# A change to a kernel

A Trainium2 kernel in raw Bass. Each change is traced through the code before it is run; then its result is given, and at the end why.

## The inputs

From the reference program:

~~~python
D_MODEL = 1024
BATCH = 1
SEQ = 512
DEPTH = 1
D_MIX = D_MODEL
D_POOL = D_MIX // 2
POOL_WINDOWS = (2, 4, 8, 16)
N_POOL_GROUPS = len(POOL_WINDOWS)
POOL_GROUP = D_POOL // N_POOL_GROUPS
D_SSM = D_MIX - D_POOL
SSM_GROUP = 16
N_SSM_GROUPS = D_SSM // SSM_GROUP
SSM_STATE = 64
N_DIR = 2
DT_MIN = 0.001
DT_MAX = 0.1
N_EXPERT_GROUPS = 4
EXPERTS_PER_GROUP = 8
TOP_K_IN_GROUP = 2
D_EXPERT = D_MODEL // 4
D_PLE = 256
RMS_EPS = 1e-6
kernel_name = 'hymba_pool_s5_hmoe_block'
F32 = jnp.float32
~~~

The reference program's inputs, by name, type and shape:

~~~text
x: float32 [1, 512, 1024]
p: float32 [1, 1, 512, 256]
g_mix: float32 [1, 1024]
w_in: float32 [1, 1024, 1024]
pool_w: float32 [1, 4, 128, 128]
pool_scale: float32 [1, 512]
ssm_a_re: float32 [1, 2, 32, 64]
ssm_a_im: float32 [1, 2, 32, 64]
ssm_log_dt: float32 [1, 2, 32]
ssm_b_re: float32 [1, 2, 32, 64, 16]
ssm_b_im: float32 [1, 2, 32, 64, 16]
ssm_c_re: float32 [1, 2, 32, 16, 64]
ssm_c_im: float32 [1, 2, 32, 16, 64]
ssm_d: float32 [1, 512]
glu_w: float32 [1, 512, 512]
glu_b: float32 [1, 512]
w_out: float32 [1, 1024, 1024]
g_ffn: float32 [1, 1024]
router_grp_w: float32 [1, 1024, 4]
router_grp_b: float32 [1, 4]
router_exp_w: float32 [1, 4, 1024, 8]
router_exp_b: float32 [1, 4, 8]
exp_w_gate: float32 [1, 4, 8, 1024, 256]
exp_w_up: float32 [1, 4, 8, 1024, 256]
exp_w_down: float32 [1, 4, 8, 256, 1024]
g_ple: float32 [1, 1024]
ple_gate_w: float32 [1, 1024, 1024]
ple_gate_b: float32 [1, 1024]
ple_proj_w: float32 [1, 256, 1024]
g_final: float32 [1024]
~~~

## The kernel

This version passes the check below. Parts that the changes do not touch are left out, as marked.

~~~python
from contextlib import ExitStack
import concourse.bass as bass
import numpy as np
from concourse import mybir
ALU = mybir.AluOpType
ACT = mybir.ActivationFunctionType
AX = mybir.AxisListType
F32 = mybir.dt.float32
I32 = mybir.dt.int32
P = 128
T = 512
DM = 1024
NT = T // P
KC = DM // P
DP = 512
WINDOWS = (2, 4, 8, 16)
PAD = 8
PW_ = T + 2 * PAD
G = 32
CH = 16
NS = 64
L = 8
NCH = T // L
GB = 8
NB = G // GB
# ... lines 26 to 31 left out
CAP = 64
# ... lines 33 to 45 left out
def constants():
    ident = np.eye(P, dtype=np.float32)
# ... lines 48 to 60 left out
    half = (np.arange(P) // CAP).astype(np.float32)[:, None]
# ... lines 62 to 64 left out
C_ID, C_TRI, C_ONE, C_EDGE, C_NUM, C_LOW, C_PAIR, C_HALF, C_PLACE, C_END = (
    0, 128, 256, 384, 448, 480, 488, 496, 497, 625)
def at(t, parts, off, dims):
    p0, p1 = parts
    width = t.shape[1]
    return bass.AP(t, p0 * width + off, [[width, p1 - p0]] + [list(d) for d in dims])
def dr(a, off, dims):
    return bass.AP(a.tensor, off, [list(d) for d in dims])
def least(eng, sem, value):
    if isinstance(value, int) and value <= 0:
        return
    eng.wait_ge(sem, value)
class Chain:
    def __init__(self, eng, sem):
        self.eng, self.sem, self.n = eng, sem, 0
    def do(self, ins):
        ins.then_inc(self.sem, 1)
        self.n += 1
        return self.n
    def settle(self):
        self.eng.wait_ge(self.sem, self.n)
def build(nc, A, out):
    ctx = ExitStack()
    with ctx:
        def sb(name, width, dt=F32):
            return ctx.enter_context(nc.sbuf_tensor(name, [P, width], dt))
        def sem(name):
            return ctx.enter_context(nc.semaphore(name))
        def scratch(name, shape, dt=F32):
            return nc.dram_tensor(name, shape, dt, kind="Internal").ap()
        ALL = (0, P)
        FWD, BWD = (0, NS), (NS, P)
        ring = sb("ring", 12 * PIECE)
        h = sb("h", NT * DM)
        big = sb("big", KC * DM)
        ut = sb("ut", KC * T)
        moe = sb("moe", 6144)
        zbuf = sb("zbuf", NB * T + 4 * PW_)
        cst = sb("cst", C_END)
        rw = sb("rw", KC * (NG + NE))
        vec = sb("vec", 24 + 28)
# ... lines 106 to 117 left out
        vrow = sb("vrow", P)
        bank = [ctx.enter_context(nc.psum_tensor(f"bank{k}", [P, 512], F32)) for k in range(8)]
        V_MIX, V_FFN, V_PLE, V_POOL, V_D, V_GLU, V_FB = 0, 8, 36, 24, 28, 32, 44
# ... lines 121 to 126 left out
        R_U = 9216
        R_BB, R_BBI = R_U + 2048, R_U + 2048 + 528
        R_CL = R_BB + 1056
        R_W = R_CL + 1024
        R_T = R_W + 2048
# ... lines 132 to 142 left out
        R_LAM = R_X
        R_BRAW = R_X + 2560
        assert R_TMP + 1152 <= R_X and R_X + 65 * 64 <= 12 * PIECE
        B_KB, KB = 0, 48
        M_WT, M_XO, M_XN = 0, 0, 0
        M_PT, M_PW = 4096, 4096 + 2 * PW_
        M_XT, M_SG, M_HT, M_Y, M_XG = 0, 2048, 2304, 2560, 4096
        Z_SSM, Z_POOL = 0, NB * T
# ... lines 151 to 160 left out
            q += n
        assert q <= 4096
        z_d = scratch("z_d", [P, G * NCH])
        k_d = scratch("k_d", [G * CH, 15 * CH])
# ... lines 165 to 175 stand in the diff
        half_in, x1_done = sem("half_in"), sem("x1_done")
        cmb_ps = sem("cmb_ps")
        dve_step, pool_step = sem("dve_step"), sem("pool_step")
        ss_done, rms_root, rstd_done, turned_ps, ut_done = (
            sem(n) for n in ("ss_done", "rms_root", "rstd_done", "turned_ps", "ut_done"))
        xn_done, ld_winb = sem("xn_done"), sem("ld_winb")
# ... lines 182 to 195 stand in the diff
            sem(n) for n in ("scan_a", "scan_b", "xo_fwd", "xo_bwd", "y_ps", "y_even", "y_odd", "yt_ps"))
        yd_done, zg_done, glu_ps, gate_done, cat_done, wo1_ps, h_done = (
            sem(n) for n in ("yd_done", "zg_done", "glu_ps", "gate_done", "cat_done", "wo1_ps", "h_done"))
        v_done, log_ps, logit_sb = sem("v_done"), sem("log_ps"), sem("logit_sb")
# ... lines 200 to 215 left out
        ident = at(cst, ALL, C_ID, [[1, P]])
        ident32 = at(cst, (0, 32), C_ID, [[1, 32]])
        B_PIN, B_TMP, B_WT = 2, 3, 4
        E_BANK = (6, 6, 6, 4)
        PS_A2, PS_T1, PS_T2 = 0, 4 * G, 6 * G
        K_BANK = (2, 1, 6, 7, 4, 5)
        Y_BANK, A_BANK, P_BANK = (0, 1, 2, 4), (5, 6, 7), (2, 4, 2, 4)
        YT_BANK, G_BANK = (3, 0, 5, 1), (2, 4, 7, 6)
        XO_CUT = (0, 12, 24, 36, 48, 58, NCH)
        ZP_ORDER, M_ORDER = (3, 2, 1, 0), (0, 2, 1, 3)
# ... lines 226 to 231 stand in the diff
        ROOT3 = tuple(NT + t + 1 for t in range(NT))
        ROOT4 = tuple(2 * NT + t + 1 for t in range(NT))
        ORDER = [(0, 0), (0, 1)] + [x for e in range(NE - 1) for x in ((e + 1, 0), (e + 1, 1), (e, 2))] + [(NE - 1, 2)]
# ... lines 235 to 240 left out
        def place(e, k):
            i = SPOT[ORDER.index((e, k))]
            return ((ring, i * PIECE) if i < 12 else (big, (i - 12) * PIECE) if i < 16 else
                    (zbuf, (i - 16) * PIECE) if i < 18 else (h, (i - 18) * PIECE) if i < 20 else (ut, (i - 20) * PIECE))
# ... lines 245 to 265 left out
        def load_piece(eng, e, k, to, done):
            w = (wg_d, wu_d, wd_d)[k]
            eng.dma_start(at(to[0], ALL, to[1], [[1, PIECE]]),
                          w[e].rearrange("(p j) f -> p (j f)", p=P)).then_inc(done, 16)
# ... lines 270 to 278 left out
        def _(sp):
            for t in range(NT):
                sp.dma_start(at(h, ALL, t * DM, [[1, DM]]), x_d[t * P:(t + 1) * P, :]).then_inc(ld_x[t], 16)
                if t == 1:
                    sp.dma_start(cst[:, :], A["consts"]).then_inc(ld_c, 16)
            for j, done in ((0, ld_win0), (KC // 2, ld_winb)):
                sp.dma_start(at(big, ALL, j * DP, [[DP, KC // 2], [1, DP]]),
                             dr(A["w_in"], DP + j * P * DM, [[DM, P], [P * DM, KC // 2], [1, DP]])).then_inc(done, 16)
            for n, name in enumerate(("ssm_b_re", "ssm_b_im")):
                for d in range(2):
                    sp.dma_start(at(ring, (d * NS, d * NS + NS), R_BRAW + n * G * CH, [[CH, G], [1, CH]]),
                                 dr(A[name], d * G * NS * CH, [[CH, NS], [NS * CH, G], [1, CH]])
                                 ).then_inc(ld_b, 16)
            for n, name in enumerate(("ssm_c_re", "ssm_c_im")):
                for d in range(2):
                    sp.dma_start(at(ring, ALL, R_CRAW + n * 4 * P + d * NS, [[P, NB], [1, NS]]),
                                 dr(A[name], d * G * CH * NS, [[NS, P], [GB * CH * NS, NB], [1, NS]])
# ... lines 296 to 305 stand in the diff
            sp.dma_start(at(moe, ALL, M_PW, [[P, 4], [1, P]]),
                         dr(A["pool_w"], 0, [[P, P], [P * P, 4], [1, P]])).then_inc(ld_poolw, 16)
            sp.dma_start(at(rw, ALL, 0, [[NG + NE, KC], [1, NG]]),
                         dr(A["router_grp_w"], 0, [[NG, P], [P * NG, KC], [1, NG]])).then_inc(ld_poolw, 16)
            for g in range(NG):
                sp.dma_start(at(rw, ALL, NG + g * NEG, [[NG + NE, KC], [1, NEG]]),
                             dr(A["router_exp_w"], g * DM * NEG, [[NEG, P], [P * NEG, KC], [1, NEG]])
                             ).then_inc(ld_poolw, 16)
            sp.dma_start(at(rbias, ALL, 0, [[1, NG]]), dr(A["router_grp_b"], 0, [[0, P], [1, NG]])
                         ).then_inc(ld_poolw, 16)
            sp.dma_start(at(rbias, ALL, NG, [[1, NE]]), dr(A["router_exp_b"], 0, [[0, P], [1, NE]])
                         ).then_inc(ld_poolw, 16)
            for m in range(NB):
                sp.wait_ge(zs_done, m + 1)
                for g in range(GB):
                    sp.dma_start(dr(z_d, (m * GB + g) * NCH, [[G * NCH, CH], [CH * G * NCH, L], [1, NCH]]),
                                 at(zbuf, (CH * g, CH * g + CH), Z_SSM + m * T, [[NCH, L], [1, NCH]])
                                 ).then_inc(zs_stored, 16)
                sp.wait_ge(zs_stored, 16 * GB * (m + 1))
# ... lines 325 to 333 stand in the diff
                    p0 = hh * NS + row
                    sp.dma_start(dr(k_d, hh * 16 * CH * 15 * CH + lag * CH,
                                    [[15 * CH, CH], [CH * 15 * CH, 16], [1, n * CH]]),
                                 at(ring, (p0, p0 + CH), R_K + slot * CH, [[9 * CH, 16], [1, n * CH]])
                                 ).then_inc(k_stored, 16)
            sp.wait_ge(k_stored, 16 * 6)
            sp.wait_ge(cw_built, NB)
            for s in range(L):
                sp.dma_start(at(ring, (CH * s, CH * s + CH), R_T, [[P, G], [1, P]]),
                             dr(k_d, (L - 1 - s) * CH, [[15 * CH, CH], [CH * 15 * CH, G], [1, P]])
                             ).then_inc(toep_ready, 16)
# ... lines 345 to 351 stand in the diff
            weights(sp, 17)
            sp.wait_ge(y_ps, NB)
            for p in range(4):
# ... lines 355 to 375 left out
            for p in range(NPIECE, 3 * NE):
                e, k = ORDER[AFTER[p]]
                if AFTER[p] == 34:
                    sp.wait_ge(gu_ps, 12)
                    sp.dma_start(at(ring, ALL, E_PIN, [[DPLE, NT], [1, DPLE]]),
                                 dr(A["p"], 0, [[DPLE, P], [P * DPLE, NT], [1, DPLE]])).then_inc(ld_ppw, 16)
                    sp.dma_start(at(ring, ALL, E_PPW, [[DM, 2], [1, DM]]),
                                 dr(A["ple_proj_w"], 0, [[DM, P], [P * DM, 2], [1, DM]])).then_inc(ld_ppw, 16)
# ... lines 384 to 397 left out
            def load_gate(half, first, n, done):
                sp.dma_start(at(ring, ALL, E_WPLE[half] + first * 512, [[512, n], [1, 512]]),
                             dr(A["ple_gate_w"], first * P * DM + half * 512, [[DM, P], [P * DM, n], [1, 512]])
                             ).then_inc(done, 16)
            def load_pairs(t):
                sp.dma_start(at(big, ALL, t * 2 * DM, [[1, 2 * DM]]),
                             dr(pairs_d, t * P * 2 * DM, [[2 * DM, P], [1, 2 * DM]])).then_inc(ld_pairs[t], 16)
            sp.wait_ge(gu_ps, NE - 5)
            sp.wait_ge(dn_ps, NE - 6)
            sp.dma_start(at(h, ALL, 0, [[DM, NT], [1, DM]]),
                         dr(v_d, 0, [[DM, P], [P * DM, NT], [1, DM]])).then_inc(h_back, 16)
# ... lines 409 to 420 left out
            sp.dma_start(at(moe, ALL, M_BP, [[1, DM]]),
                         dr(A["ple_gate_b"], 0, [[0, P], [1, DM]])).then_inc(ld_fin, 16)
            sp.dma_start(at(moe, ALL, M_GF, [[1, DM]]),
                         dr(A["g_final"], 0, [[0, P], [1, DM]])).then_inc(ld_fin, 16)
# ... lines 425 to 435 left out
        def _(act):
            def copy(o, i, signal):
                act.activation(o, i, ACT.Copy).then_inc(signal, 1)
            def mean_root(src, junk, ss, t, done):
                act.activation(junk, src, ACT.Square, accum_out=at(small, ALL, ss + t, [[1, 1]])).then_inc(done, 1)
            def warm(k, function=ACT.Sqrt):
                act.activation(at(small, ALL, S_WARM + k, [[1, 1]]), at(small, ALL, S_EPS, [[1, 1]]), function)
# ... lines 443 to 449 stand in the diff
            act.dma_start(at(ring, (0, G), R_LAM, [[NS, 2], [1, NS]]),
                          dr(A["ssm_a_re"], 0, [[NS, G], [G * NS, 2], [1, NS]])).then_inc(ld_dt, 16)
            act.dma_start(at(ring, (0, G), R_LAM + P, [[NS, 2], [1, NS]]),
                          dr(A["ssm_a_im"], 0, [[NS, G], [G * NS, 2], [1, NS]])).then_inc(ld_small, 16)
# ... lines 454 to 458 left out
            def x_root(t):
                act.wait_ge(ss_done, t + 1)
                act.activation(at(small, ALL, S_RS + t, [[1, 1]]), at(small, ALL, S_SS + t, [[1, 1]]), ACT.Sqrt,
                               bias=at(small, ALL, S_EPS, [[1, 1]]), scale=1.0 / DM).then_inc(rms_root, 1)
# ... lines 463 to 473 left out
            for d in range(2):
                act.activation(at(ring, (0, G), R_LAM + 4 * P + d * NS, [[1, NS]]),
                               at(ring, (0, G), R_LAM + d * NS, [[1, NS]]), ACT.Exp,
                               scale=at(ring, (0, G), R_LAM + 2 * P + 2 + d, [[1, 1]])).then_inc(early, 1)
            warm(2, ACT.Sin)
            for j in range(KC):
                act.wait_ge(turned_ps, j + 1)
                take(j, V_MIX)
                if j == 2:
                    act.wait_ge(lam_red, 1)
                    act.activation(lam(8), lam(7), ACT.Sin).then_inc(lam_sin, 1)
                    act.activation(lam(9), lam(7), ACT.Sin, scale=0.5).then_inc(lam_sin, 1)
            def zs_out(m):
                act.wait_ge(win_ps, m + 1)
                copy(at(zbuf, ALL, Z_SSM + m * T, [[1, NCH], [NCH, L]]),
                     at(bank[m % 2], ALL, 0, [[L, NCH], [1, L]]), zs_done)
            zs_out(0)
            act.wait_ge(pow_done, 1)
            for ri in range(2):
                pw = R_PW + ri * 9 * G
                copy(at(bank[B_PIN], FWD, ri * L * G, [[G, L], [1, G]]),
                     at(ring, FWD, pw + 7 * G, [[-G, L], [1, G]]), pin_done)
                copy(at(bank[B_PIN], BWD, ri * L * G, [[1, L * G]]), at(ring, BWD, pw, [[1, L * G]]), pin_done)
            act.wait_ge(c_ps, 2)
            act.activation(at(ring, ALL, R_CL, [[1, 512]]), bank[4][:, :], ACT.Copy).then_inc(c_done, 1)
            act.activation(at(ring, ALL, R_CL + 512, [[1, 512]]), bank[5][:, :], ACT.Copy, scale=-1.0
                           ).then_inc(c_done, 1)
            act.activation(at(vec, ALL, V_POOL, [[1, 28]]), bank[6][:, 0:28], ACT.Copy).then_inc(c_done, 1)
# ... lines 502 to 508 stand in the diff
            def e_out(b):
                act.wait_ge(e_ps, b + 1)
                src = bank[E_BANK[b]]
                copy(at(ring, FWD, R_X + 64 + b * GB, [[1, GB], [64, NCH]]),
# ... lines 513 to 518 stand in the diff
            def xo_out(c):
                a, b = XO_CUT[c:c + 2]
                act.wait_ge(scan_b, b - 2)
                copy(at(moe, FWD, M_XO + a, [[NCH, 2 * G], [1, b - a]]),
                     at(ring, FWD, R_X + 64 * a, [[1, 2 * G], [64, b - a]]), xo_fwd)
                if b < NCH:
                    copy(at(moe, BWD, M_XO + NCH - b, [[NCH, 2 * G], [1, b - a]]),
                         at(ring, BWD, R_X + 64 * (b - 1), [[1, 2 * G], [-64, b - a]]), xo_bwd)
            zs_out(1)
            wt_out(0, 0)
            zs_out(2)
            wt_out(0, 1)
# ... lines 531 to 546 stand in the diff
            for k in range(6):
                n = 3 * 9 * CH if k < 5 else 9 * CH
                act.wait_ge(k_ps, k + 1)
                copy(at(ring, ALL, R_K + k * 27 * CH, [[1, n]]), bank[K_BANK[k]][:, 0:n], k_done)
            def a_out(i):
                m = ZP_ORDER[i]
# ... lines 553 to 562 stand in the diff
                act.wait_ge(wo0_ps, n + 1)
                least(act, wo0_done, n - 1)
                copy(at(moe, ALL, M_PT + (n % 2) * 512, [[1, 512]]), bank[A_BANK[n % 3]][:, :], wo0_sb)
            wo0_out(0)
# ... lines 567 to 575 left out
            for b in (0, 2):
                act.wait_ge(y_ps, b + 1)
# ... lines 578 to 590 left out
            def scaled_rows(t):
# ... lines 592 to 594 left out
                act.activation(hv, hv, ACT.Copy, scale=at(small, ALL, S_RS2 + t, [[1, 1]])).then_inc(v_done, 1)
            for t in range(NA):
# ... lines 597 to 599 left out
                act.activation(at(small, ALL, S_ROOT2 + t, [[1, 1]]), at(small, ALL, S_SS2 + t, [[1, 1]]), ACT.Sqrt,
                               bias=at(small, ALL, S_EPS, [[1, 1]]), scale=1.0 / DM).then_inc(rms_root, 1)
# ... lines 602 to 609 left out
            act.activation(at(small, ALL, S_ROOT2 + t, [[1, 1]]), at(small, ALL, S_SS2 + t, [[1, 1]]), ACT.Sqrt,
                           bias=at(small, ALL, S_HALF, [[1, 1]]), scale=1.0 / DM).then_inc(rms_root, 1)
# ... lines 612 to 668 left out
            def root(ss, rs, junk, t, count):
                mean_root(at(h, ALL, t * DM, [[1, DM]]), at(ring, ALL, junk + t * DM, [[1, DM]]), ss, t, ss_done)
                act.wait_ge(ss_done, NT + count)
                act.activation(at(small, ALL, rs + t, [[1, 1]]), at(small, ALL, ss + t, [[1, 1]]), ACT.Sqrt,
                               bias=at(small, ALL, S_EPS, [[1, 1]]), scale=1.0 / DM).then_inc(rms_root, 1)
# ... lines 674 to 683 left out
            def square_half(n, col):
                act.wait_ge(gated, n + 1)
                act.activation(at(ring, ALL, E_SG + n * 512, [[1, 512]]), at(h, ALL, n * 512, [[1, 512]]), ACT.Square,
                               accum_out=at(small, ALL, col, [[1, 1]])).then_inc(ss_done, 1)
# ... lines 688 to 703 left out
            act.activation(at(small, ALL, S_RS4 + NT - 1, [[1, 1]]), at(small, ALL, S_SS4 + NT - 1, [[1, 1]]), ACT.Sqrt,
                           bias=at(small, ALL, S_HALF, [[1, 1]]), scale=1.0 / DM).then_inc(rms_root, 1)
        @block.vector
        def _(dve):
# ... lines 708 to 710 left out
            def seq(ins):
                own.do(ins)
                own.settle()
# ... lines 714 to 733 left out
            dve.wait_ge(ld_small, 16)
# ... lines 735 to 761 left out
            def grid(off, dims):
                return at(ring, ALL, off, dims)
# ... lines 764 to 792 left out
            dve.wait_ge(ld_b, 64)
# ... lines 794 to 805 left out
            def e_out(b):
                dve.wait_ge(e_ps, b + 1)
                src = bank[E_BANK[b] + 1]
                dve.tensor_copy(at(ring, FWD, R_X + 64 + G + b * GB, [[1, GB], [64, NCH]]),
                                at(src, FWD, 0, [[NCH, GB], [1, NCH]])).then_inc(e_done, 1)
                dve.tensor_copy(at(ring, BWD, R_X + 64 * NCH + G + b * GB, [[1, GB], [-64, NCH]]),
                                at(src, BWD, 0, [[NCH, GB], [1, NCH]])).then_inc(e_done, 1)
            dve.wait_ge(pin_done, 4)
            for b in range(NB):
                for hb in range(2):
# ... lines 816 to 828 left out
                    own.settle()
                    own.do(tt(w_r, w_r, tmp, ALU.subtract))
                    own.do(tt(w_i, pw_r, b_i, ALU.mult))
                    own.settle()
# ... lines 833 to 836 left out
                    e_out(0)
            e_out(1)
            own.do(dve.memset(grid(R_X, [[1, 64]]), 0.0))
# ... lines 840 to 853 stand in the diff
            lanes = bank[B_TMP]
            a_re2, a_im2 = at(lanes, ALL, PS_A2, [[G, 2], [1, G]]), at(lanes, ALL, PS_A2 + 2 * G, [[G, 2], [1, G]])
            t1, t2 = at(lanes, ALL, PS_T1, [[G, 2], [1, G]]), at(lanes, ALL, PS_T2, [[G, 2], [1, G]])
            def scan_step(n):
                prev, new = R_X + n * 64 + 64, R_X + n * 64 + 128
                tt(t1, a_re2, grid(prev, [[G, 2], [1, G]]), ALU.mult).then_inc(scan_a, 1)
                tt(t2, a_im2, grid(prev, [[G, 2], [1, G]]), ALU.mult).then_inc(scan_a, 1)
                dve.wait_ge(scan_a, n * 3 + 1)
                tt(grid(new, [[1, 2 * G]]), grid(new, [[1, 2 * G]]), at(lanes, ALL, PS_T1, [[1, 2 * G]]),
                   ALU.add).then_inc(scan_a, 1)
                dve.wait_ge(scan_a, n * 3 + 3)
                tt(grid(new, [[G, 2], [1, G]]), grid(new, [[G, 2], [1, G]]),
# ... lines 866 to 870 left out
            dve.tensor_copy(at(moe, BWD, M_XO + NCH - b, [[NCH, 2 * G], [1, b - a]]),
                            at(ring, BWD, R_X + 64 * (b - 1), [[1, 2 * G], [-64, b - a]])).then_inc(xo_bwd, 1)
            for b in (1, 3):
                dve.wait_ge(y_ps, b + 1)
# ... lines 875 to 879 left out
            for m in range(NB):
                dve.wait_ge(gate_done, m + 1)
                tt(at(ut, ALL, (4 + m) * T, [[1, L], [L, NCH]]), at(ring, ALL, R_ZG + m * T, [[NCH, L], [1, NCH]]),
                   at(ring, ALL, R_YC + m * T, [[NCH, L], [1, NCH]]), ALU.mult).then_inc(cat_done, 1)
# ... lines 884 to 892 left out
            def turned(t):
                least(dve, log_ps, t - 1)
                for n in range(2):
                    dve.wait_ge(turned_ps, KC + 1 + (t if t < NA else NA + n))
                    tt(at(moe, ALL, M_XG + t % 2 * DM + n * 512, [[P, 4], [1, P]]),
                       at(bank[H_BANK[t] + n], ALL, 0, [[P, 4], [1, P]]),
                       at(vec, ALL, V_FB + 4 * n, [[1, 4], [0, P]]), ALU.mult).then_inc(ut_done, 1)
# ... lines 900 to 913 left out
            dve.wait_ge(ld_poolw, 16 * 8)
# ... lines 915 to 1027 left out
            def x_out(k, signal, rows=0, gain=V_FFN):
                for n in range(2):
                    if rows:
                        dve.wait_ge(xT_ps, rows - 1 + n)
                    tt(at(moe, ALL, M_XT + k * DM + n * 512, [[P, 4], [1, P]]), at(bank[n * 6], ALL, 0, [[P, 4], [1, P]]),
                       at(vec, ALL, gain + 4 * n, [[1, 4], [0, P]]), ALU.mult).then_inc(signal, 1)
# ... lines 1034 to 1039 left out
            def tokens(o, table, done):
                dve.tensor_scalar(o, table, 1, None, ALU.logical_shift_right).then_inc(done, 1)
            def half_rows(o, table, done):
                dve.tensor_scalar(o, table, 2.0, cv(C_HALF, [[1, 1]]), ALU.mult, ALU.add).then_inc(done, 1)
# ... lines 1044 to 1048 left out
            def hidden(src, signal):
                for j in range(2):
                    tt(at(vrow, (j * CAP, j * CAP + CAP), 0, [[1, P]]), at(moe, (0, CAP), M_SG + j, [[2, P]]),
                       at(src, (CAP, P), j, [[2, P]]), ALU.mult).then_inc(signal, 1)
# ... lines 1053 to 1059 left out
            def step(e):
# ... lines 1061 to 1140 left out
            def turned_g_ple(t):
                for n in range(2):
                    dve.wait_ge(turned_ps, KC + 1 + NT + 2 * t + n + 1)
                    tt(at(ut, ALL, 4 * n * T + t * P, [[T, 4], [1, P]]), at(bank[2 * t + n], ALL, 0, [[P, 4], [1, P]]),
                       at(vec, ALL, V_PLE + 4 * n, [[1, 4], [0, P]]), ALU.mult).then_inc(ut_done, 1)
# ... lines 1146 to 1168 left out
            dve.wait_ge(ld_fin, 32)
# ... lines 1170 to 1191 left out
        def _(pool):
            own = Chain(pool, pool_step)
            def seq(ins):
                own.do(ins)
                own.settle()
# ... lines 1197 to 1203 stand in the diff
            def grid(off, dims):
                return at(ring, ALL, off, dims)
            pool.wait_ge(c_done, 2)
            cl, cn = grid(R_CL, [[1, 512]]), grid(R_CL + 512, [[1, 512]])
            own.do(pool.tensor_tensor(grid(R_CS, [[1, 512]]), cn, cl, ALU.add))
            own.do(pool.tensor_tensor(grid(R_CD, [[1, 512]]), cn, cl, ALU.subtract))
            pool.wait_ge(pow_done, 1)
            for ri in range(2):
                pw, pc = R_PW + ri * 9 * G, R_PC + ri * 9 * G
                own.settle()
                seq(pool.tensor_copy(at(ring, FWD, pc, [[1, 9 * G]]), at(ring, FWD, pw, [[1, 9 * G]])))
                seq(pool.tensor_copy(at(ring, BWD, pc, [[1, G]]), at(ring, BWD, pw, [[1, G]])))
                seq(pool.tensor_copy(at(ring, BWD, pc + G, [[G, 8], [1, G]]),
# ... lines 1217 to 1219 left out
            for b in range(NB):
                g0 = b * GB
                gsc = [[9 * CH, GB], [CH, 9], [1, CH]]
                pw_r, pw_i, pw_s = (grid(R_PC + k * 9 * G + g0, [[1, GB], [G, 9], [0, CH]]) for k in range(3))
                c_r, c_s, c_d = (grid(k + g0 * CH, [[CH, GB], [0, 9], [1, CH]]) for k in (R_CL, R_CS, R_CD))
                o_r, o_n = grid(R_CW + g0 * 9 * CH, gsc), grid(R_CWN + g0 * 9 * CH, gsc)
                tmp = grid(R_TMP, gsc)
                own.settle()
                own.do(pool.tensor_tensor(tmp, pw_s, c_r, ALU.mult))
                own.do(pool.tensor_tensor(o_r, pw_i, c_d, ALU.mult))
                own.do(pool.tensor_tensor(o_n, pw_r, c_s, ALU.mult))
                own.settle()
                seq(pool.tensor_tensor(o_r, tmp, o_r, ALU.add))
                pool.tensor_tensor(o_n, o_n, tmp, ALU.subtract).then_inc(cw_built, 1)
# ... lines 1234 to 1242 stand in the diff
                    dst = M_PT + k * PW_
# ... lines 1244 to 1252 stand in the diff
                                              ALU.mult))
                own.settle()
                zi = at(zbuf, ALL, z + PAD, [[1, T]])
                pool.tensor_tensor(zi, at(moe, ALL, mean, [[1, T]]), zi, ALU.subtract).then_inc(diff_done, 1)
                pool.wait_ge(diff_done, step + 1)
            for n in range(2 * NT):
                pool.wait_ge(wo0_sb, n + 1)
                hv = at(h, ALL, n * 512, [[1, 512]])
                pool.tensor_tensor(hv, hv, at(moe, ALL, M_PT + (n % 2) * 512, [[1, 512]]), ALU.add
# ... lines 1262 to 1275 left out
            def rows_in(k, index, done):
                pool.indirect_dma_start(at(moe, ALL, M_XG + k * DM, [[1, DM]]), None, v_d,
                                        bass.IndirectOffsetOnAxis(ap=index, axis=0),
                                        bounds_check=T - 1, oob_is_err=False).then_inc(done, 16)
            def rows_out(k, index, done):
                pool.indirect_dma_start(pairs, bass.IndirectOffsetOnAxis(ap=index, axis=0),
                                        at(moe, ALL, M_Y + k * 512, [[1, 512]]), None,
                                        bounds_check=4 * T - 1, oob_is_err=False).then_inc(done, 16)
# ... lines 1284 to 1309 left out
            with pool.If(most(pool) > CAP):
# ... lines 1311 to 1316 left out
                with pool.Fori(1, ROUNDS) as r:
                    with pool.Fori(0, NE) as e:
# ... lines 1319 to 1324 left out
                        for k in range(2):
                            pool.dma_start(at(tblw, (k * CAP, (k + 1) * CAP), 0, [[1, NE]]),
                                           dr(tbl_d, place, [[NE, CAP], [1, NE]])).then_inc(o_tbl, 16)
# ... lines 1328 to 1338 left out
            for n in range(2 * (NT - 1)):
                sg, hv = at(ring, ALL, E_SG + n * 512, [[1, 512]]), at(h, ALL, n * 512, [[1, 512]])
                pool.wait_ge(gate_sb, n + 1)
                seq(pool.tensor_tensor(sg, sg, at(zbuf, ALL, n * 512, [[1, 512]]), ALU.mult))
                pool.tensor_tensor(hv, hv, sg, ALU.add).then_inc(gated, 1)
        @block.tensor
        def _(pe):
            def mm(o, a, b, start, stop, loose=False):
                return pe.matmul(o, a, b, start=start, stop=stop, skip_group_check=loose)
            def rv(off, n, parts=ALL):
                return at(ring, parts, off, [[1, n]])
            def win(m, dst, col, between=None):
                order = (1, 3, 5, 7, 0, 2, 4, 6)
                for j in order:
                    if between and j == order[4]:
                        between()
# ... lines 1355 to 1362 stand in the diff
                pe.wait_ge(xn_done, t + 1)
                for j in range(KC):
                    if t == 0 and j == KC - 1:
# ... lines 1366 to 1368 left out
                    last = pe.transpose(bank[j][:, t * P:(t + 1) * P], at(moe, ALL, M_XN + t * DM + j * P, [[1, P]]),
                                        ident)
                    if t == NT - 1:
                        last.then_inc(turned_ps, 1)
            def lam_turned():
                pe.wait_ge(lam_done, 1)
                pe.wait_ge(ut_done, KC)
                for k, src in enumerate((12, 13, 14, 15)):
                    last = pe.transpose(bank[7][:, k * G:(k + 1) * G], lam(src), ident32)
                last.then_inc(lam_ps, 1)
            pe.wait_ge(ld_win0, 16)
            for j in range(KC):
                pe.wait_ge(ut_done, j + 1)
                if j == KC // 2:
                    pe.wait_ge(ld_winb, 16)
                if j == KC // 2 + 1:
                    lam_turned()
# ... lines 1386 to 1393 stand in the diff
            pe.transpose(bank[6][:, 0:28], at(vrow, (0, 28), 0, [[1, P]]), at(cst, (0, 28), C_ID, [[1, 28]])
                         ).then_inc(c_ps, 1)
            def z_ssm(m, between=None):
                least(pe, zs_done, m - 1)
                win(m, m % 2, 0, between).then_inc(win_ps, 1)
            def z_pool(i, between=None):
                pe.wait_ge(ld_win1, 16)
                if i < 2:
                    pe.wait_ge(zs_done, i + 3)
                else:
                    pe.wait_ge(zp_done, i - 1)
# ... lines 1405 to 1421 stand in the diff
                least(pe, wt_done, 2 * (2 * b + hb))
                for ri in range(2):
                    for g in range(4 * hb, 4 * hb + 4):
                        last = pe.transpose(bank[B_WT + ri][:, (g % 4) * P:(g % 4 + 1) * P],
                                            rv(R_W + ri * 1024 + g * P, P), ident)
                last.then_inc(wt_ps, 1)
            z_ssm(1)
            pe.wait_ge(c_done, 3)
            z_ssm(2, lambda: w_rows(0, 0))
# ... lines 1431 to 1448 stand in the diff
                for hh in range(2):
                    g = hh * 16 + pos
                    for k, c_off in enumerate((R_CW, R_CWN)):
                        last = mm(dst[hh * NS:(hh + 1) * NS, col:col + 9 * CH],
                                  at(big, ALL, B_KB + (k * G + g) * KB, [[1, NS]]),
# ... lines 1454 to 1460 stand in the diff
                least(pe, a_done, i - 1)
                mm(bank[P_BANK[i]][:, :], at(moe, ALL, M_PW + m * P, [[1, P]]),
                   at(zbuf, ALL, Z_POOL + m * PW_ + PAD, [[1, T]]), True, True).then_inc(a_ps, 1)
            def wout(n, dst, chunks):
                t, half = n // 2, n % 2
                for c in chunks:
                    if n == 0 and c >= 4:
                        pe.wait_ge(cat_done, c - 3)
                    last = mm(bank[dst][:, :], at(ut, ALL, c * T + t * P, [[1, P]]),
                              at(big, ALL, c * DM + half * 512, [[1, 512]]), c == chunks[0], c == chunks[-1])
                return last
            def wout0(n):
                least(pe, wo0_sb, n - 2)
                wout(n, A_BANK[n % 3], (3, 2, 1, 0)).then_inc(wo0_ps, 1)
            def wout0_part(n, chunks):
                t, half = n // 2, n % 2
                for c in chunks:
# ... lines 1478 to 1495 stand in the diff
            for n in range(3, 7):
                wout0(n)
            pe.wait_ge(toep_ready, 16 * L)
            pe.wait_ge(zp_done, 4)
            def chunk_rows(b, hh):
                return bank[Y_BANK[b]][hh * NS:(hh + 1) * NS, :]
            for b in range(NB):
# ... lines 1503 to 1511 stand in the diff
                        for hh in range(2):
                            g = 16 * hh + 4 * b + k
                            last = mm(chunk_rows(b, hh)[:, k * P:(k + 1) * P],
                                      at(moe, ALL, M_XO + ri * 2048 + g * NCH, [[1, NCH]]),
                                      rv(c_off + g * 9 * CH + CH, P), False, k == 3 and ri == 1, True)
                last.then_inc(y_ps, 1)
            def y_turned(m):
                hh, half = m // 2, m % 2
                pe.wait_ge(y_even, half + 1)
                pe.wait_ge(y_odd, half + 1)
                parts = (hh * NS, (hh + 1) * NS)
                for s in range(L):
                    last = pe.transpose(bank[YT_BANK[m]][:, s * NCH:(s + 1) * NCH],
# ... lines 1525 to 1537 left out
            pe.wait_ge(ld_glu, 16)
# ... lines 1539 to 1546 left out
            pe.wait_ge(ld_wout1, 16)
# ... lines 1548 to 1618 left out
            def p_rows():
                pe.wait_ge(ld_ppw, 32)
# ... lines 1621 to 1625 left out
            def proj(e, n):
                t, half = n // 2, n % 2
# ... lines 1628 to 1742 left out
            def gate(n):
                t, half = n // 2, n % 2
# ... lines 1745 to 1758 left out
            pe.wait_ge(ld_wple, 32)
# ... lines 1760 to 1784 left out
~~~

## The check

Each version is built for the chip and then run in the instruction-level simulator with its race detector on. The run must end, and the outputs must be finite and agree with the reference within bounds. A version can fail by a data race, a semaphore race, a deadlock, NaN or inf, wrong values, a read of memory that it has not written, or a refusal by the build. The simulator fills memory that was never written with NaN and refuses most reads of bytes that still belong to an earlier tile.

## Change 1, to the kernel above

~~~diff
--- before.py
+++ after.py
@@ -165,11 +165,11 @@
         v_d = scratch("v_d", [T, DM])
         tbl_d = scratch("tbl_d", [T * NE, 1], I32)
         pairs_d = scratch("pairs_d", [4 * T, DM // 2])
-        ld_c, ld_small, ld_vec, ld_win0, ld_win1, ld_b, ld_craw, ld_poolw = (
-            sem(n) for n in ("ld_c", "ld_small", "ld_vec", "ld_win0", "ld_win1", "ld_b", "ld_craw", "ld_poolw"))
+        ld_c, ld_small, ld_win0, ld_win1, ld_b, ld_craw, ld_poolw = (
+            sem(n) for n in ("ld_c", "ld_small", "ld_win0", "ld_win1", "ld_b", "ld_craw", "ld_poolw"))
         ld_x = [sem(f"ld_x{t}") for t in range(NT)]
-        ld_wout0, ld_wlow, ld_wout1, ld_glu, ld_ppw, ld_wple, ld_fin = (
-            sem(n) for n in ("ld_wout0", "ld_wlow", "ld_wout1", "ld_glu", "ld_ppw", "ld_wple", "ld_fin"))
+        ld_wout0, ld_wout1, ld_glu, ld_ppw, ld_wple, ld_fin = (
+            sem(n) for n in ("ld_wout0", "ld_wout1", "ld_glu", "ld_ppw", "ld_wple", "ld_fin"))
         gu_ready = [sem(f"gu_ready{k}") for k in range(LOADS)]
         down_ready = [sem(f"down_ready{k}") for k in range(LOADS)]
         h_back = sem("h_back")
@@ -182,14 +182,15 @@
         c_ps, c_done, early, ld_dt, lam_red, lam_sin, lam_done, lam_ps = (
             sem(n) for n in ("c_ps", "c_done", "early", "ld_dt", "lam_red", "lam_sin",
                              "lam_done", "lam_ps"))
-        ld_gain, kb_done = sem("ld_gain"), sem("kb_done")
+        kb_zero, kb_done = sem("kb_zero"), sem("kb_done")
+        es_ps, es_done, zw_done = sem("es_ps"), sem("es_done"), sem("zw_done")
         pow_done, pin_done = sem("pow_done"), sem("pin_done")
         win_ps, zs_done, zs_stored = sem("win_ps"), sem("zs_done"), sem("zs_stored")
         u_ready = [sem(f"u_ready{m}") for m in range(NB)]
         w_built, wt_ps, wt_done, e_ps, e_done = (
             sem(n) for n in ("w_built", "wt_ps", "wt_done", "e_ps", "e_done"))
-        cw_built, k_ps, k_done, k_stored, toep_ready, tu_done = (
-            sem(n) for n in ("cw_built", "k_ps", "k_done", "k_stored", "toep_ready", "tu_done"))
+        cw_built, k_ps, k_done, k_stored, toep_ready = (
+            sem(n) for n in ("cw_built", "k_ps", "k_done", "k_stored", "toep_ready"))
         zp_ps, zp_done, diff_done, a_ps, a_done, wo0_ps, wo0_sb, wo0_done = (
             sem(n) for n in ("zp_ps", "zp_done", "diff_done", "a_ps", "a_done", "wo0_ps", "wo0_sb", "wo0_done"))
         scan_a, scan_b, xo_fwd, xo_bwd, y_ps, y_even, y_odd, yt_ps = (
@@ -226,6 +227,10 @@
         def y_split(b):
             return (at(ring, ALL, R_Y + b // 2 * 2 * T + b % 2 * 4 * CH, [[CH, 4], [P, L], [1, CH]]),
                     at(bank[Y_BANK[b]], ALL, 0, [[P, 4], [CH, L], [1, CH]]))
+        def es_rows(b, half, col, n):
+            if b < 3:
+                return at(moe, ALL, M_PT + half * 512 + col, [[1, n]])
+            return at(zbuf, ALL, Z_POOL + half * PW_ + PAD + col, [[1, n]])
         PP_BANK = (0, 6)
         P_ROWS, P_PROJ = 19, (21, 23, 25, 27)
         H_BANK = (0, 2, 4, 2)
@@ -296,10 +301,10 @@
                                  ).then_inc(ld_craw, 16)
             for n, name in enumerate(("pool_scale", "ssm_d", "glu_b")):
                 sp.dma_start(at(vrow, (4 * n, 4 * n + 4), 0, [[1, P]]),
-                             dr(A[name], 0, [[P, 4], [1, P]])).then_inc(ld_vec, 16)
-            sp.dma_start(at(vec, ALL, V_FFN, [[1, KC]]), dr(A["g_ffn"], 0, [[KC, P], [1, KC]])).then_inc(ld_vec, 16)
-            sp.dma_start(at(vrow, (12, 20), 0, [[1, P]]), dr(A["g_ple"], 0, [[P, KC], [1, P]])).then_inc(ld_vec, 16)
-            sp.dma_start(at(vrow, (20, 28), 0, [[1, P]]), dr(A["g_ffn"], 0, [[P, KC], [1, P]])).then_inc(ld_vec, 16)
+                             dr(A[name], 0, [[P, 4], [1, P]])).then_inc(ld_craw, 16)
+            sp.dma_start(at(vec, ALL, V_FFN, [[1, KC]]), dr(A["g_ffn"], 0, [[KC, P], [1, KC]])).then_inc(ld_craw, 16)
+            sp.dma_start(at(vrow, (12, 20), 0, [[1, P]]), dr(A["g_ple"], 0, [[P, KC], [1, P]])).then_inc(ld_craw, 16)
+            sp.dma_start(at(vrow, (20, 28), 0, [[1, P]]), dr(A["g_ffn"], 0, [[P, KC], [1, P]])).then_inc(ld_craw, 16)
             sp.dma_start(at(big, ALL, KC * DP, [[DP, KC], [1, DP]]),
                          dr(A["w_in"], 0, [[DM, P], [P * DM, KC], [1, DP]])).then_inc(ld_win1, 16)
             sp.wait_ge(turned_ps, KC)
@@ -325,9 +330,9 @@
                 sp.dma_start(at(ring, ALL, R_U + m * T, [[1, T]]),
                              dr(z_d, m * T, [[G * NCH, P], [1, T]])).then_inc(u_ready[m], 16)
             sp.wait_ge(k_ps, 6)
-            for c, done in ((2, ld_wout0), (0, ld_wlow)):
+            for c in (2, 0):
                 sp.dma_start(at(big, ALL, c * DM, [[DM, 2], [1, DM]]),
-                             dr(A["w_out"], c * P * DM, [[DM, P], [P * DM, 2], [1, DM]])).then_inc(done, 16)
+                             dr(A["w_out"], c * P * DM, [[DM, P], [P * DM, 2], [1, DM]])).then_inc(ld_wout0, 16)
             sp.wait_ge(k_done, 6)
             for hh in range(2):
                 for row, slot, lag, n in ((0, 1, 8, 7), (CH, 2, 0, 7), (2 * CH, 0, 7, 1)):
@@ -345,7 +350,7 @@
             sp.wait_ge(zp_ps, NB)
             sp.dma_start(at(big, ALL, 4 * DM, [[DM, 4], [1, DM]]),
                          dr(A["w_out"], 4 * P * DM, [[DM, P], [P * DM, 4], [1, DM]])).then_inc(ld_wout1, 16)
-            sp.wait_ge(tu_done, 1)
+            sp.wait_ge(y_ps, 1)
             sp.dma_start(at(ring, ALL, R_GLU, [[DP, 4], [1, DP]]),
                          dr(A["glu_w"], 0, [[DP, P], [P * DP, 4], [1, DP]])).then_inc(ld_glu, 16)
             sp.wait_ge(a_ps, NB)
@@ -443,7 +448,7 @@
             def take(j, gain):
                 act.activation(at(ut, ALL, j * T, [[1, T]]), bank[j][:, :], ACT.Copy, scale=vcol(gain + j)
                                ).then_inc(ut_done, 1)
-            act.dma_start(at(vrow, (32, 32 + KC), 0, [[1, P]]), dr(A["g_mix"], 0, [[P, KC], [1, P]])).then_inc(ld_gain, 16)
+            act.dma_start(at(vrow, (32, 32 + KC), 0, [[1, P]]), dr(A["g_mix"], 0, [[P, KC], [1, P]])).then_inc(ld_c, 16)
             for d in range(2):
                 act.dma_start(at(ring, (0, G), R_LAM + 2 * P + d, [[1, 1]]),
                               dr(A["ssm_log_dt"], d * G, [[1, G], [1, 1]])).then_inc(ld_dt, 16)
@@ -502,7 +507,7 @@
             def wt_out(b, hb):
                 act.wait_ge(wt_ps, 2 * b + hb + 1)
                 if b >= 2:
-                    act.wait_ge(e_ps, b - 1)
+                    act.wait_ge(es_ps, b - 1)
                 for ri in range(2):
                     copy(at(moe, ALL, M_WT + (b % 2) * 2048 + ri * 1024 + hb * 512, [[1, 512]]),
                          bank[B_WT + ri][:, :], wt_done)
@@ -513,6 +518,28 @@
                      at(src, FWD, 0, [[NCH, GB], [1, NCH]]), e_done)
                 copy(at(ring, BWD, R_X + 64 * NCH + b * GB, [[1, GB], [-64, NCH]]),
                      at(src, BWD, 0, [[NCH, GB], [1, NCH]]), e_done)
+            def es_out(b):
+                act.wait_ge(es_ps, b + 1)
+                if b in (1, 2):
+                    act.wait_ge(e_ps, b)
+                for half in range(2):
+                    copy(es_rows(b, half, 0, 512), bank[E_BANK[b] + half][:, :], es_done)
+            def kb_out():
+                act.wait_ge(kb_zero, 1)
+                kb = [[KB * G, 2], [KB, G], [1, CH]]
+                bb = [[R_BBI - R_BB, 2], [CH, G], [1, CH]]
+                copy(at(big, FWD, B_KB, kb), at(ring, FWD, R_BB, bb), kb_done)
+                copy(at(big, BWD, B_KB + CH, kb), at(ring, BWD, R_BB, bb), kb_done)
+                copy(at(big, ALL, B_KB + 2 * CH, kb), at(ring, ALL, R_BB, bb), kb_done)
+            def zw_out(i):
+                if i == 0:
+                    act.wait_ge(kb_done, 3)
+                    act.wait_ge(cw_built, 1)
+                act.wait_ge(zp_done, i + 1)
+                least(act, diff_done, i - 1)
+                act.activation(at(ring, ALL, R_BB + i % 2 * PW_, [[1, PW_]]),
+                               at(zbuf, ALL, Z_POOL + ZP_ORDER[i] * PW_, [[1, PW_]]), ACT.Copy,
+                               scale=1.0 / WINDOWS[ZP_ORDER[i]]).then_inc(zw_done, 1)
             def zp_out(i):
                 act.wait_ge(zp_ps, i + 1)
                 copy(at(zbuf, ALL, Z_POOL + ZP_ORDER[i] * PW_ + PAD, [[1, T]]), bank[i % 2][:, :], zp_done)
@@ -531,16 +558,23 @@
             wt_out(1, 0)
             zs_out(3)
             wt_out(1, 1)
+            es_out(0)
+            wt_out(2, 0)
             e_out(0)
-            wt_out(2, 0)
             wt_out(2, 1)
+            es_out(1)
             zp_out(0)
+            wt_out(3, 0)
             e_out(1)
-            wt_out(3, 0)
             wt_out(3, 1)
-            zp_out(1)
+            kb_out()
+            es_out(2)
+            es_out(3)
             e_out(2)
             e_out(3)
+            zp_out(1)
+            zw_out(0)
+            zw_out(1)
             warm(2, ACT.Gelu_apprx_tanh)
             zp_out(2)
             act.wait_ge(wt_ps, 2 * NB)
@@ -553,10 +587,13 @@
                 act.wait_ge(a_ps, i + 1)
                 act.activation(at(ut, ALL, m * T, [[1, T]]), bank[P_BANK[i]][:, :], ACT.Copy, scale=vcol(V_POOL + m)
                                ).then_inc(a_done, 1)
+            zw_out(2)
             xo_out(0)
             zp_out(3)
-            for i in range(3):
-                a_out(i)
+            a_out(0)
+            a_out(1)
+            zw_out(3)
+            a_out(2)
             xo_out(1)
             a_out(3)
             def wo0_out(n):
@@ -840,14 +877,9 @@
             seq(dve.tensor_copy(at(bank[B_TMP], ALL, PS_A2, [[1, 4 * G]]), at(small, ALL, S_A2, [[1, 4 * G]])))
             dve.wait_ge(win_ps, NB)
             kb = [[KB * G, 2], [KB, G], [1, CH]]
-            bb = [[R_BBI - R_BB, 2], [CH, G], [1, CH]]
             own.do(dve.memset(at(big, FWD, B_KB + CH, kb), 0.0))
-            own.do(dve.memset(at(big, BWD, B_KB, kb), 0.0))
             own.settle()
-            own.do(dve.tensor_copy(at(big, FWD, B_KB, kb), at(ring, FWD, R_BB, bb)))
-            own.do(dve.tensor_copy(at(big, BWD, B_KB + CH, kb), at(ring, BWD, R_BB, bb)))
-            own.settle()
-            dve.tensor_copy(at(big, ALL, B_KB + 2 * CH, kb), grid(R_BB, bb)).then_inc(kb_done, 1)
+            dve.memset(at(big, BWD, B_KB, kb), 0.0).then_inc(kb_zero, 1)
             e_out(2)
             e_out(3)
             dve.wait_ge(e_done, 16)
@@ -1197,7 +1229,7 @@
             own.do(pool.memset(at(gidx_all, ALL, NE // 2, [[1, 1]]), 0))
             seq(pool.memset(fill[:, :], EMPTY))
             pool.dma_start(dr(tbl_d, 0, [[P, P], [1, P]]), fill[:, :]).then_inc(tbl_filled, 16)
-            pool.wait_ge(ld_c, 16)
+            pool.wait_ge(ld_c, 32)
             own.do(pool.tensor_copy(pair_i[:, :], at(cst, ALL, C_PAIR, [[1, 2 * NT]])))
             for off in (0, PAD + T):
                 own.do(pool.memset(at(zbuf, ALL, Z_POOL + off, [[PW_, 4], [1, PAD]]), 0.0))
@@ -1234,9 +1266,9 @@
                 pool.wait_ge(cw_built, b + 1)
             for step, i in enumerate(ZP_ORDER):
                 w = WINDOWS[i]
-                pool.wait_ge(zp_done, step + 1)
+                pool.wait_ge(zw_done, step + 1)
                 z = Z_POOL + i * PW_
-                src, base, n, k = zbuf, z, 1, 0
+                src, base, n, k = ring, R_BB + step % 2 * PW_, 1, 0
                 own.settle()
                 while n < w:
                     width = PW_ - 2 * n + 1
@@ -1244,9 +1276,7 @@
                     seq(pool.tensor_tensor(at(moe, ALL, dst, [[1, width]]), at(src, ALL, base, [[1, width]]),
                                            at(src, ALL, base + n, [[1, width]]), ALU.add))
                     src, base, n, k = moe, dst, 2 * n, 1 - k
-                mean = M_PT + k * PW_
-                seq(pool.tensor_scalar(at(moe, ALL, mean, [[1, T]]), at(moe, ALL, base + PAD - w // 2, [[1, T]]),
-                                       1.0 / w, None, ALU.mult))
+                mean = base + PAD - w // 2
                 for side in range(2):
                     ev = at(moe, ALL, mean + side * (T - PAD), [[1, PAD]])
                     own.do(pool.tensor_tensor(ev, ev, at(cst, ALL, C_EDGE + (2 * i + side) * PAD, [[1, PAD]]),
@@ -1355,8 +1385,7 @@
                     last = mm(bank[dst][:, :], at(big, ALL, col + j * DP + m * P, [[1, P]]),
                               at(ut, ALL, j * T, [[1, T]]), j == order[0], j == order[-1])
                 return last
-            pe.wait_ge(ld_c, 16)
-            pe.wait_ge(ld_gain, 16)
+            pe.wait_ge(ld_c, 32)
             pe.transpose(bank[7][:, (NT - 1) * P:(NT - 1) * P + KC], at(vrow, (32, 32 + KC), 0, [[1, P]]),
                          at(cst, (32, 32 + KC), C_ID + 32, [[1, KC]])).then_inc(c_ps, 1)
             for t in range(NT):
@@ -1386,8 +1415,7 @@
                 last = mm(bank[0][:, :], at(big, ALL, j * DP, [[1, P]]), at(ut, ALL, j * T, [[1, T]]),
                           j == 0, j == KC - 1)
             last.then_inc(win_ps, 1)
-            pe.wait_ge(ld_craw, 64)
-            pe.wait_ge(ld_vec, 96)
+            pe.wait_ge(ld_craw, 16 * 10)
             for ri in range(2):
                 for m in range(NB):
                     pe.transpose(bank[4 + ri][:, m * P:(m + 1) * P], rv(R_CRAW + ri * 512 + m * P, P), ident)
@@ -1405,17 +1433,25 @@
                 if i == 3:
                     pe.wait_ge(k_done, 2)
                 win(ZP_ORDER[i], i % 2, KC * DP, between).then_inc(zp_ps, 1)
-            def end_states(b):
+            def states_rows(b):
                 pe.wait_ge(wt_done, 4 * (b + 1))
                 pe.wait_ge(u_ready[b], 16)
-                least(pe, e_done, min(4 * b, 8))
+                least(pe, e_done, 4 * b if b < 3 else 0)
                 if b == 3:
                     pe.wait_ge(wt_done, 4 * NB)
+                for q in range(GB // 2):
+                    for hh in range(2):
+                        g = 2 * q + hh
+                        last = mm(bank[E_BANK[b] + q // 2][hh * NCH:(hh + 1) * NCH, q % 2 * 2 * P:(q % 2 + 1) * 2 * P],
+                                  rv(R_U + (b * GB + g) * NCH, NCH),
+                                  at(moe, ALL, M_WT + (b % 2) * 2048 + g * P, [[1024, 2], [1, P]]), True, True)
+                last.then_inc(es_ps, 1)
+            def states_turned(b):
+                pe.wait_ge(es_done, 2 * (b + 1))
                 for ri in range(2):
-                    for g in range(GB):
-                        last = mm(bank[E_BANK[b] + ri][:, g * NCH:(g + 1) * NCH],
-                                  at(moe, ALL, M_WT + (b % 2) * 2048 + ri * 1024 + g * P, [[1, P]]),
-                                  rv(R_U + (b * GB + g) * NCH, NCH), True, True)
+                    for q in range(GB // 2):
+                        last = pe.transpose(bank[E_BANK[b] + ri][:, q * P:(q + 1) * P],
+                                            es_rows(b, q // 2, (q % 2 * 2 + ri) * P, P), ident)
                 last.then_inc(e_ps, 1)
             def w_rows(b, hb):
                 pe.wait_ge(w_built, 2 * b + hb + 1)
@@ -1431,18 +1467,26 @@
             w_rows(0, 1)
             z_ssm(3, lambda: w_rows(1, 0))
             w_rows(1, 1)
-            end_states(0)
+            states_rows(0)
             w_rows(2, 0)
-            z_pool(0, lambda: w_rows(2, 1))
-            end_states(1)
+            states_turned(0)
+            def second_states():
+                w_rows(2, 1)
+                states_rows(1)
+            def last_states():
+                states_rows(2)
+                states_rows(3)
+                states_turned(2)
+                states_turned(3)
+            z_pool(0, second_states)
             w_rows(3, 0)
-            z_pool(1, lambda: w_rows(3, 1))
-            end_states(2)
-            end_states(3)
+            states_turned(1)
+            w_rows(3, 1)
+            z_pool(1, last_states)
             z_pool(2)
             pe.wait_ge(e_done, 4 * NB)
             pe.wait_ge(cw_built, NB)
-            pe.wait_ge(kb_done, 1)
+            pe.wait_ge(kb_done, 3)
             pe.wait_ge(zp_done, 2)
             for pos in range(16):
                 dst, col = bank[K_BANK[pos // 3]], pos % 3 * 9 * CH
@@ -1454,7 +1498,6 @@
                                   rv(c_off + g * 9 * CH, 9 * CH), k == 0, k == 1)
                 if pos % 3 == 2 or pos == 15:
                     last.then_inc(k_ps, 1)
-            z_pool(3)
             def pool_out(i):
                 m = ZP_ORDER[i]
                 pe.wait_ge(diff_done, i + 1)
@@ -1478,18 +1521,19 @@
                     got = mm(bank[A_BANK[n]][:, :], at(ut, ALL, c * T + t * P, [[1, P]]),
                              at(big, ALL, c * DM + half * 512, [[1, 512]]), c == 3, c == 0, True)
                 return got
-            pe.wait_ge(ld_poolw, 16 * 8)
-            pe.wait_ge(k_done, 6)
-            pool_out(0)
-            pool_out(1)
-            pe.wait_ge(ld_wout0, 16)
+            def first_pools():
+                pe.wait_ge(ld_poolw, 16 * 8)
+                pe.wait_ge(k_done, 6)
+                pool_out(0)
+                pool_out(1)
+            z_pool(3, first_pools)
+            pe.wait_ge(ld_wout0, 32)
             pe.wait_ge(a_done, 2)
             wout0_part(0, (3, 2))
             pool_out(2)
             wout0_part(1, (3, 2))
             pool_out(3)
             wout0_part(2, (3, 2))
-            pe.wait_ge(ld_wlow, 16)
             pe.wait_ge(a_done, 4)
             for n in range(3):
                 wout0_part(n, (1, 0)).then_inc(wo0_ps, 1)
@@ -1503,9 +1547,8 @@
                 for k in range(4):
                     for hh in range(2):
                         g = 16 * hh + 4 * b + k
-                        last = mm(chunk_rows(b, hh)[:, k * P:(k + 1) * P], rv(R_U + g * NCH, NCH), rv(R_T + g * P, P),
+                        mm(chunk_rows(b, hh)[:, k * P:(k + 1) * P], rv(R_U + g * NCH, NCH), rv(R_T + g * P, P),
                                   k == 0, False, True)
-            last.then_inc(tu_done, 1)
             def y_rows(b):
                 for k in range(4):
                     for ri, c_off in enumerate((R_CW, R_CWN)):
~~~

### Trace

1. The hunks in diff order.
- Semaphores `ld_vec`, `ld_wlow`, `ld_gain`, `tu_done` go; `kb_zero`, `es_ps`, `es_done`, `zw_done` come.
- `es_rows` maps an area in `moe` at M_PT (b<3) or in `zbuf` (b=3).
- Six vector loads move onto `ld_craw`, both `w_out` loads onto `ld_wout0`, and the g_mix load onto `ld_c`.
- The GLU load waits `y_ps` 1.
- ACT: `wt_out` gate, new `es_out`, `kb_out`, `zw_out`, new call order.
- DVE keeps only the zeroing of KB.
- Pool: `ld_c` 32, windows read from `ring` at R_BB, in-place mean.
- PE: new waits, `end_states` split into `states_rows` and `states_turned`, `z_pool(3)` with pool products inside.

2. Merged counts. `ld_craw`: 4 C loads, 3 vectors, g_ffn, g_ple, g_ffn, so 10 x 16 = 160, and PE waits `16 * 10`. `ld_c`: one load from SP and one from ACT, 32; both printed waiters ask 32. `ld_wout0`: 2 x 16 = 32, waited 32. Each wait is the full total, so no partial mix of increments can meet it.

3. GLU load. `tu_done` fired after the last U/T product. `y_ps` 1 fires on the last product of `y_rows(0)`, later on PE. The Trainium skill's TensorE page states that matmuls complete in program order, so the new gate implies the old one. PE needs `ld_glu` only after the y work. Closed.

4. State algebra. `states_rows(b)`: for q=0, hh=1, g=1, lhsT is R_U [128, 64] and rhs is W at g*P with `[[1024, 2], [1, P]]`, 256 columns. The output is bank E_BANK, partitions 64:128, columns 0:256, as (ri, state). For q=3, hh=1, g=7: the second bank, columns 256:512. Partition 64 with 64 rows is a legal column position, and each product is its own start/stop, with 256 fp32 inside one bank. `states_turned` takes column (q%2*2+ri)*128 of half q//2: q=3, ri=1 gives 384 of half 1, correct. The transpose gives states on partitions and columns q*128 + hh*64 + chunk = g*64 + chunk, the old layout that `e_out` reads. The rhs element count equals that of the output.

5. Are the banks free? Banks 6/7 are rewritten by `states_turned` after `es_done` 2(b+1). `states_rows(1)` waits `e_done` 4 and `states_rows(2)` waits 8; each `e_out(b)` gives 2 on ACT and 2 on DVE, and `e_out(1)` cannot start until `e_ps` 2, which follows the wait for 4. So 4 cannot be met by later increments. b=3 uses banks 4/5, guarded by `wt_done` 16. `k` products wait `e_done` 16. Closed.

6. SBUF staging. `es_out(1)` overwrites M_PT after `e_ps` 1, `es_out(2)` after `e_ps` 2. Columns 4096 to 5120 stay below M_PW = 5152. b=3 sits in zones 0 and 1 at offset 8 to 520, clear of pads; `zp_out(2)` writes zone 1 after `zp_ps` 3, and PE issued `states_turned(3)` before `zp_ps` 2. `wt_out(2,*)` rewrites W slot 0 after `es_ps` 1, `wt_out(3,*)` slot 1 after `es_ps` 2, the right readers.

7. Does the new order cycle? PE reaches `states_rows(0)` with `wt_done` 4; ACT has issued `wt_out(1,1)` and waits `es_ps` 1. PE does `w_rows(2,0)` (`wt_done` 8), then `states_turned(0)` on `es_done` 2. ACT then takes `wt_out(2,0)`, `e_out(0)`, `wt_out(2,1)`; PE supplies `wt_ps` 6 in `z_pool(0)`. `states_rows(1)` needs `e_done` 4, including DVE's `e_out(0)`, which needs only `e_ps` 1. The condition placing that call within DVE's loop is left out; any spot after the fifth `w_built` serves. Next `es_out(1)`, `zp_out(0)` on `zp_ps` 1, `wt_out(3,0)` on `wt_ps` 7, `e_out(1)` on `e_ps` 2, `wt_out(3,1)`. `kb_out` waits `kb_zero`, which DVE reaches after `e_out(1)` and `win_ps` 4. Then `es_out(2)`, `es_out(3)` meet `last_states`, and the turned blocks free `e_out(2)`, `e_out(3)`. No cycle appears in the printed lines.

8. KB. DVE settles its chain, so reads of R_BB by the W build are over before `kb_zero`. It zeroes FWD +CH and BWD +0; ACT fills FWD +0, BWD +CH, ALL +2CH, disjoint columns. `kb_done` 3 equals ACT's three copies, and PE waits 3.

9. `zw_out`. It overwrites R_BB with two 528-wide slots, 1056 in all, ending exactly at R_CL. `zw_out(0)` waits `kb_done` 3. Its pads come from Pool's memsets, which a settle precedes `cw_built` 1; ACT waits that. The zone body is ordered by `zp_done`. Slot reuse: `zw_out(2)` waits `diff_done` 1, `zw_out(3)` waits 2. The address of R_K lies in a left-out line, so an overlap there cannot be shown.

10. Pool windows. Scaling before the sum gives the same mean. For w=16, mean = base + 0 and 512 columns lie inside width 513; for w=2, 7 + 512 = 519 within 527. Pool's M_PT writes follow `zw_done` 1, which ACT issues after `e_out(3)` saw `e_ps` 4, so PE's reads of the staging are over. Pool's overwrite of `zi` follows `zw_done`, ACT's read being finished.

11. `z_pool(3, first_pools)`. Could `a_out(0)` write `ut` row 3 while the second half of `z_pool(3)`, j = 0, 2, 4, 6, still reads `ut`? `a_ps` 1 now rises inside that window sum, so `a_ps` alone does not protect rows 0 and 2, written by later `a_out` calls. But ACT issues `zp_out(3)` first, and it blocks on `zp_ps` 4, the end of that sum. Closed by ACT's queue. Liveness: `first_pools` needs `k_done` 6 and `diff_done` 2, and ACT issued `zw_out(0)`, `zw_out(1)` before the k copies. `pool_out(3)` needs `zw_out(3)`, which stands before `a_out(2)` and needs `zp_done` 4 and `diff_done` 2. No loop.

12. Forecast. No fault follows from the printed lines. The riskiest new access is `a_out` on `ut` against the split `z_pool(3)`, closed by `zp_out(3)` ahead of it on ACT. Remaining doubt lies in ring addresses and the DVE call position that are left out. The version is expected to pass.

Verdict before the run: it passes the check (chance of passing: 77 in 100).

### Result

The version passed the check. It also gave the right result on a Trainium2 chip.

## Why change 1 passed

A near version failed with a data race:

~~~text
RaceCondition: Single-core race (core 0)
READ(zbuf) without proper synchronization with prior op WRITE(zbuf) which is Pool instruction #9, but this READ is only synchronized with Pool instructions through #4.
Prior Instruction I-2366 :  PL Memset out=[dt.float32@zbuf_set+2048:[[4160, 128], [528, 4], [1, 8]]] mode=Const constant=0  update:S[pool_step]++1
Current Instruction I-542 : ACT Activation wait:S[zp_done]>=1 out=[dt.float32@ring_set+11264:[[24576, 128], [1, 528]]] in=[dt.float32@zbuf_set+3632:[[4160, 128], [1, 528]], 0, 0.0625, 0] func=ActivationFunctionType.Copy  update:S[zw_done]++1
~~~

From that version to this one:

~~~diff
--- before.py
+++ after.py
@@ -535,4 +535,5 @@
                 if i == 0:
                     act.wait_ge(kb_done, 3)
+                    act.wait_ge(cw_built, 1)
                 act.wait_ge(zp_done, i + 1)
                 least(act, diff_done, i - 1)
@@ -589,7 +590,7 @@
             zw_out(2)
             xo_out(0)
+            zp_out(3)
             a_out(0)
             a_out(1)
-            zp_out(3)
             zw_out(3)
             a_out(2)
~~~

The weakest place is `zw_out(0)`. ACT copies a whole 528-column zone, pads included, while the pads come from Pool: `own.do(pool.memset(at(zbuf, ALL, Z_POOL + off, ...), 0.0))`. `zp_done` counts only ACT's own copies of the 512 middle columns, so it orders nothing against that memset. The near version stopped on this pair: the Pool memset at 2048, step 528, and the activation reading 3632 = 2048 + 3 x 528 with scale 0.0625 = 1/16. `act.wait_ge(cw_built, 1)` closes it. By the code, Pool runs `own.settle()` in the `cw_built` loop before the first `cw_built` increment, so every earlier `own.do` has completed. In the kernel before the change Pool itself read the zone, after its own `own.settle()`.

The other differing line moves `zp_out(3)` ahead of `a_out(0)`. `first_pools` raises `a_ps` to 2 inside `z_pool(3)`, whose later products read `ut` rows 0, 2, 4, 6, and `a_out(1)` writes row 2. `zp_out(3)` waits `zp_ps` 4, which follows that sum. The near version lacks this order; its run stopped at the pad race, so a row 2 race there is likely but not run.

The trace in hindsight. Step 9 decided it: it names the Pool pads, whose memset is the prior write in the near version's message, and the wait for `cw_built` 1 that orders them. Step 11 found the second ordering line.

Step 11 is false in "does not protect rows 0 and 2": row 0 is written by `a_out(3)` after `a_ps` 4, whose `pool_out(3)` PE issues after `z_pool(3)` ends. Row 2 alone is exposed.

Step 7 is false in "reaches `states_rows(0)` with `wt_done` 4": `w_rows(1, 1)` has already waited for 6; 4 is only the later wait's value.

Steps 7, 8 and 9 leaned on left-out lines: the place of DVE's `e_out(0)`, the W build, and the address of R_K. The pass, and the chip's right result, leave no fault from those in this version.

To carry over. When a read moves to another engine and widens to a whole buffer, list every writer of each part, padding included, and find for each a wait on the new engine that follows that writer's completion.
